# A change to a kernel

A Trainium2 kernel in raw Bass. Each change is traced through the code before it is run; then its result is given, and at the end why.

## The inputs

From the reference program:

~~~python
D_MODEL = 1024
BATCH = 1
SEQ = 256
DEPTH = 2
DEC_BATCH = 1
DEC_SEQ = 256
PAST_LEN = 128
N_EVEN = (DEPTH + 1) // 2
N_ODD = DEPTH // 2
ALPHA = (2.0 * DEPTH) ** 0.25
BETA = (8.0 * DEPTH) ** -0.25
LN_EPS = 1e-5
D_FF = 2816
CONV_W = 4
CONV_PAD_LEFT = 2
ML_WIDTH = D_MODEL
ML_HEADS = 4
ML_DH = ML_WIDTH // ML_HEADS
ML_QKV_BLOCK = 4
ML_NBLK = ML_WIDTH // ML_QKV_BLOCK
ML_CHUNK = 128
LRU_WIDTH = D_MODEL
LRU_BLOCKS = 16
LRU_BDIM = LRU_WIDTH // LRU_BLOCKS
LRU_C = 8.0
HG_HEADS = 8
HG_DH = 128
HG_WIDTH = HG_HEADS * HG_DH
HG_CHUNK = 16
RET_HEADS = 4
RET_DK = 256
RET_DV = 256
RET_QK_WIDTH = RET_HEADS * RET_DK
RET_WIDTH = RET_HEADS * RET_DV
RET_CHUNK = 128
ROPE_BASE = 10000.0
EVEN_SIZES = [ML_WIDTH, ML_WIDTH, LRU_WIDTH, LRU_WIDTH]
ODD_SIZES = [HG_WIDTH] * 5 + [RET_QK_WIDTH, RET_QK_WIDTH, RET_WIDTH, RET_WIDTH]
EVEN_IN = sum(EVEN_SIZES)
ODD_IN = sum(ODD_SIZES)
kernel_name = 'hybrid_bidir_mlstm_rglru_hgrn2_retnet_encoder'
~~~

The reference program's inputs, by name, type and shape:

~~~text
x_prompt: float32 [1, 256, 1024]
x_sample: float32 [1, 256, 1024]
ffn_a_w_in: float32 [2, 1024, 5632]
ffn_a_w_out: float32 [2, 2816, 1024]
ffn_b_w_in: float32 [2, 1024, 5632]
ffn_b_w_out: float32 [2, 2816, 1024]
ln_g: float32 [2, 3, 1024]
ln_b: float32 [2, 3, 1024]
ev_w_in: float32 [1, 1024, 4096]
ev_w_out: float32 [1, 2048, 1024]
ml_conv_w: float32 [1, 4, 1024]
ml_conv_b: float32 [1, 1024]
ml_wq: float32 [1, 256, 4, 4]
ml_wk: float32 [1, 256, 4, 4]
ml_wv: float32 [1, 256, 4, 4]
ml_w_ig: float32 [1, 2, 3072, 4]
ml_b_ig: float32 [1, 2, 4]
ml_w_fg: float32 [1, 2, 3072, 4]
ml_b_fg: float32 [1, 2, 4]
ml_norm_g: float32 [1, 1024]
lru_conv_w: float32 [1, 4, 1024]
lru_conv_b: float32 [1, 1024]
lru_w_a: float32 [1, 2, 16, 64, 64]
lru_b_a: float32 [1, 2, 1024]
lru_w_x: float32 [1, 2, 16, 64, 64]
lru_b_x: float32 [1, 2, 1024]
lru_lambda: float32 [1, 2, 1024]
od_w_in: float32 [1, 1024, 9216]
od_w_out: float32 [1, 2048, 1024]
hg_lb_logits: float32 [2, 1024]
hg_norm_g: float32 [1, 1024]
ret_norm_g: float32 [1, 1024]
~~~

## The kernel

This version passes the check below. Parts that the changes do not touch are left out, as marked.

~~~python
from contextlib import ExitStack
import concourse.bass as bass
import numpy as np
from concourse import mybir
F32 = mybir.dt.float32
F32R = mybir.dt.float32r
U8 = mybir.dt.uint8
ALU = mybir.AluOpType
ACT = mybir.ActivationFunctionType
P = 128
SEQS, L = 2, 256
T = SEQS * L
SB = L // P
NB = SEQS * SB
D = 1024
KD = D // P
FF = 2816
FT = FF // P
KH = FT // 2
DEPTH = 2
ALPHA = (2.0 * DEPTH) ** 0.25
EPS = 1e-5
IN_SLOTS, OUT_SLOTS = 2 * FT, 2 * KD
EV_SLOTS, OD_SLOTS = 5 * KD, 10 * KD
NH = 4
HT = 2
HG = 8
LEVELS = 7
BY_ACT = (0, 2, 4, 6)
BY_DVE = tuple(k for k in range(KD) if k not in BY_ACT)
SUB_POOL = (4, 5, 6, 7)
LOW_DVE = (4, 7)
# ... lines 33 to 38 stand in the diff
                  ("lb", 2 * KD), ("hg_g", KD), ("ret_g", KD)):
    VEC[_name] = sum(n for _, n in VEC.values()), _n
NV = sum(n for _, n in VEC.values())
CON = {}
for _name, _n in (("ident", P), ("mean_d", P), ("mean_256", P), ("ones", P), ("tri", 2 * L), ("bd", 32),
                  ("mean_128", P)):
    CON[_name] = sum(n for _, n in CON.values()), _n
NC = sum(n for _, n in CON.values())
NO = 2 * L + NH * 3 * P
def build(nc, a):
    off = [(nc.sbuf_base + 63) // 64 * 64]
    def at(name, shape, dt, where):
        return nc.alloc_sbuf_tensor_at(name, shape, dt, offset=where)
    def size(shape, dt):
        n = 1
        for s in shape[1:]:
            n *= s
        return (n * (1 if dt == U8 else 4) + 31) // 32 * 32
    def sb(name, shape, dt=F32, area=off):
        t = at("sb_" + name, shape, dt, area[0])
        area[0] += size(shape, dt)
        assert area[0] <= nc.sbuf_usable_end, (name, area[0], nc.sbuf_usable_end)
        return t
    w4 = sb("w4", [P, 3, KD, 4])
    wf = sb("wf", [P, 2, KD, 4, NH])
    off[0] = (off[0] + 511) // 512 * 512
    x = sb("x", [P, KD, T])
    xh = sb("xh", [P, KD, T], F32R)
    xl = sb("xl", [P, KD, T], F32R)
    raw = sb("raw", [P, 2, KH * P])
    wh = sb("wh", [P, 2, KH * P], F32R)
    wl = sb("wl", [P, 2, KH * P], F32R)
    con = sb("con", [P, NC - P])
    mean_r = sb("mean_r", [P, P], F32R)
# ... lines 73 to 79 stand in the diff
    gT = sb("gT", [P, 2, NB, NH])
    odd_area = [off[0]]
# ... lines 82 to 89 stand in the diff
    fa = [free]
    hh = sb("hh", [P, FT, T], F32R, fa)
    hl = sb("hl", [P, FT, T], F32R, fa)
    sg = sb("sg", [P, 2, T], F32, fa)
    hf = sb("hf", [P, 2, T], F32, fa)
    lt = at("sb_lt", [P, 4, T], F32, fa[0] - 4 * T * 4)
# ... lines 96 to 101 stand in the diff
    yB = ma[0]
    yhB = sb("yhB", [P, KD, T], F32R, ma)
    ylB = sb("ylB", [P, KD, T], F32R, ma)
    q_all = at("sb_q_all", [P, KD, T], F32, free)
    k_all = at("sb_k_all", [P, KD, T], F32, free + KD * T * 4)
    tmp = ma[0]
    va = [tmp]
    vT = sb("vT", [P, NB, D], F32, va)
    e0 = [ev_area[0] - 4 * T * 4]
    cc = sb("cc", [P, T], F32, e0)
    cv = sb("cv", [P, SEQS, L], F32, e0)
    gw = sb("gw", [P, 2, P], F32, e0)
    bd = sb("bd", [P, 3, P], F32, e0)
    assert e0[0] <= ev_area[0]
    e1 = [va[0]]
    gf = at("sb_gf", [NH, 2, T], F32, ev_area[0] - 2 * T * 4)
    th = sb("th", [P, 2, 2, T], F32, e1)
    la = sb("la", [P, 2, T], F32, e1)
    lgl = sb("lgl", [P, T], F32, e1)
    e1[0] += 256
    e2 = [e1[0]]
# ... lines 123 to 127 left out
    g1 = sb("g1", [NH, 2, T], F32, e2)
    g2 = sb("g2", [NH, 2, T], F32, e2)
# ... lines 130 to 168 left out
    def vc(name, i, n=1):
        return vec[:, bass.ds(VEC[name][0] + i, n)]
# ... lines 171 to 179 left out
    def spread(ap, B):
        return ap[:, :, :, None].to_broadcast([P, 2, T // (2 * B), B])
    with ExitStack() as ctx:
        ps = ctx.enter_context(nc.psum_tensor("ps", [P, 8, T], F32))
        def sem(name):
            return ctx.enter_context(nc.semaphore("s_" + name))
        const_in, odd_in, out_done = sem("const_in"), sem("odd_in"), sem("out_done")
        x_in = [[sem(f"x_in{q}_{k}") for k in range(0, KD, 2)] for q in range(SEQS)]
        raw_in, bd_in = [sem("raw_in0"), sem("raw_in1")], sem("bd_in")
        hi_done, lo_done, w_used = sem("hi_done"), sem("lo_done"), sem("w_used")
        prep_d, prep_a = sem("prep_d"), sem("prep_a")
        step_done = sem("step_done")
        y_done, mean_mm, sum_done, sq_done = sem("y_done"), sem("mean_mm"), sem("sum_done"), sem("sq_done")
        centre_in, mean_r_in = sem("centre_in"), sem("mean_r_in")
        var_mm, var_in, rstd_done = sem("var_mm"), sem("var_in"), sem("rstd_done")
        half_mm = sem("half_mm")
        msq_done, mean_ev, sub_done, sub_pool = sem("msq_done"), sem("mean_ev"), sem("sub_done"), sem("sub_pool")
        x_dve, x_act, xh_done, xl_pool, xl_dve = (sem(n) for n in ("x_dve", "x_act", "xh_done", "xl_pool", "xl_dve"))
        scaled = sem("scaled")
        silu_done, glu_done, h_done = sem("silu_done"), sem("glu_done"), sem("h_done")
# ... lines 200 to 207 stand in the diff
            sem(n) for n in ("den_mm", "abs_done", "dmax_done", "att_done", "z_done"))
        pv_mm, hv_done, hsq_done = (sem(n) for n in ("pv_mm", "hv_done", "hsq_done"))
        hvar_mm, hvar_in, hrstd_done = sem("hvar_mm"), sem("hvar_in"), sem("hrstd_done")
        mix_done = sem("mix_done")
        lzero, lu_ev, lx_done, lg_mm, gelu_done, lt_done = (
            sem(n) for n in ("lzero", "lu_ev", "lx_done", "lg_mm", "gelu_done", "lt_done"))
        la_done, lw_done, lsq_done, lix_done = (
            sem(n) for n in ("la_done", "lw_done", "lsq_done", "lix_done"))
        a_sig, a_i, a_q, a_kq, a_g, a_vt_mm, a_vt = (
            sem(n) for n in ("a_sig", "a_i", "a_q", "a_kq", "a_g", "a_vt_mm", "a_vt"))
        a_diag_mm, a_diag, a_cp, a_lv_mm, a_up, a_pred = (
            sem(n) for n in ("a_diag_mm", "a_diag", "a_cp", "a_lv_mm", "a_up", "a_pred"))
        a_off_mm, a_off, a_pv, a_sq, a_var, a_vin, a_rstd = (
            sem(n) for n in ("a_off_mm", "a_off", "a_pv", "a_sq", "a_var", "a_vin", "a_rstd"))
        r_q, r_k, rv_ev, rg_ev, rvt_mm, rvt_ev, rqk_mm, ratt_done, rz_ev, rz_done = (
            sem(n) for n in ("r_q", "r_k", "rv_ev", "rg_ev", "rvt_mm", "rvt_ev", "rqk_mm", "ratt_done", "rz_ev",
                             "rz_done"))
        rsq_done = sem("rsq_done")
        kinds = ["ffn", "even", "ffn", "ffn", "odd", "ffn"]
        own = {"ffn": IN_SLOTS, "even": EV_SLOTS, "odd": OD_SLOTS}
# ... lines 228 to 318 left out
        def _(pool):
            pool.sem_inc(lo_done, 2)
            def lo(kt, sl):
                pool.wait_ge(hi_done, sl.n + 3)
                n = kt * P
                pool.tensor_tensor(wl[:, sl.par, 0:n], raw[:, sl.par, 0:n], wh[:, sl.par, 0:n].bitcast(F32),
                                   ALU.subtract).then_inc(lo_done, 1)
# ... lines 326 to 329 left out
                    for j in range(1, 3):
                        lo(kt, Slot(n0, i, 2, j))
                lo(kt, Slot(n0, n // 2 - 1, 2, 1))
                if last:
                    lo(last, Slot(n0, n // 2 - 1, 2, 2))
            def low_of_x(n, q, tiles):
                g = SEQS * n + q
                for k in tiles:
                    pool.wait_ge(xh_done, KD * g + k + 1)
                    if n and k in BY_ACT:
                        pool.wait_ge(x_act, len(BY_ACT) * (g - SEQS) + upto(BY_ACT, k))
                    pool.tensor_tensor(xl[:, k, part(q)], x[:, k, part(q)], xh[:, k, part(q)].bitcast(F32),
                                       ALU.subtract).then_inc(xl_pool, 1)
            def centre(ln):
                pool.wait_ge(mean_ev, ln + 1)
                pool.wait_ge(sq_done, KD * ln + KD - 1)
                for k in SUB_POOL:
                    pool.tensor_tensor(x[:, k, part(0)], x[:, k, part(0)], lt[:, 1, part(0)],
                                       ALU.subtract).then_inc(sub_pool, 1)
            for q in range(SEQS):
                lo(KD, Slot(0, 0, 2, q))
# ... lines 351 to 357 stand in the diff
                if kind == "ffn":
                    los(IN_SLOTS, KD, n0, KH, begun=True)
                    los(OUT_SLOTS, KH, n0 + IN_SLOTS, 0)
                elif kind == "even":
                    los(EV_SLOTS, KD, n0, KD, begun=True)
                    los(KD, KD, n0 + EV_SLOTS, KD if more else 0)
                else:
                    los(OD_SLOTS, KD, n0, KD, begun=True)
                    los(KD, KD, n0 + OD_SLOTS, KD if more else 0)
                centre(st)
                if more:
                    if kind == "ffn":
                        lo(KD, Slot(stages[st + 1][1], 0, 2, 0))
                        low_of_x(st + 1, 0, LOW_POOL[:3])
                    else:
                        low_of_x(st + 1, 0, LOW_POOL[:1])
                    lo(KD, Slot(stages[st + 1][1], 0, 2, 1))
                    low_of_x(st + 1, 0, LOW_POOL[3:] if kind == "ffn" else LOW_POOL[1:])
                    low_of_x(st + 1, 1, LOW_POOL)
        @block.tensor
        def _(pe):
# ... lines 379 to 584 left out
            def even(n0, st, rest):
# ... lines 586 to 598 left out
                def inner(t):
# ... lines 600 to 614 left out
                    mm.then_inc(vt_mm, 1)
# ... lines 616 to 642 left out
                                               q_all[:, HT * h + z, q * L:(q + 1) * L],
                                               start=z == 0, stop=z == HT - 1)
                    mm.then_inc(qk_mm, 1)
                pe.wait_ge(rows_a, 7)
                pe.wait_ge(q_ev, KD)
                pe.wait_ge(k_ev, KD)
                keys_queries(0)
                pe.wait_ge(g_done, 1)
                for d in range(2):
                    for b in range(NB):
                        o = (d * NB + b) * NH
                        mm = pe.transpose(ps[:, 4, o:o + NH], gi[:, d, b * P:(b + 1) * P], ident[0:NH, 0:NH])
                mm.then_inc(gT_mm, 1)
                def early_out(f, ks=None):
                    def y_b(k):
                        if f == 0 and k in (0, KD - 1):
                            pe.wait_ge(mix_done, KD - (k == 0))
                        return yhB[:, k, :]
                    proj(EV_F_BANKS[f], KD, sl(EV_F[f]), y_b, lambda k: ylB[:, k, :], ks=ks)
                pe.wait_ge(vt_ev, KD)
                for h in range(NH):
# ... lines 664 to 683 stand in the diff
                    elif h == 2:
                        pe.wait_ge(z_done, 3)
                        early_out(5)
                    else:
                        pe.wait_ge(z_done, 5)
                        of_x(0, sl(EV_Z[3, 0]))
                    for d, E in enumerate((Ef, Eb)):
                        pe.wait_ge(s_done, 2 * h + d + 1)
                        for q in range(SEQS):
                            pe.matmul(ps[:, 2 + d, q * L:(q + 1) * L], cn("ones"), E[:, q, 0:L], start=True, stop=False)
                            o = q * L + (P if d == 0 else 0)
                            mm = pe.matmul(ps[:, 2 + d, o:o + P], cn("ones"), E[:, q, L:L + P], start=False, stop=True)
                        mm.then_inc(den_mm, 1)
                    if h == 0:
                        early_out(1)
                    elif h == 1:
                        pe.wait_ge(part_in, 3)
                        early_out(4)
                    elif h == 2:
                        pe.wait_ge(z_done, 4)
                        of_x(0, sl(EV_Z[2, 0]))
# ... lines 705 to 915 left out
            for st, (kind, n0, fi) in enumerate(stages):
                if kind == "ffn":
                    ffn_in(fi, n0, st, rest)
                    if st == 0:
                        pe.wait_ge(const_in, 16 * 8)
                        pe.wait_ge(mean_r_in, 1)
# ... lines 922 to 934 left out
                            return y_h[:, k, :]
                        return tile
                    if kind == "even":
                        pe.wait_ge(dmax_done, 2 * NH)
                        pe.wait_ge(part_in, KD - 1)
                    else:
                        pe.wait_ge(hv_done, 2 * NH)
                    rest = out_phase(st, n0 + own[kind], KD, [(y, lambda k: y_l[:, k, :])])
            for k in sorted(rest):
                rest[k]()
        @block.scalar
        def _(act):
            def split(kt, sl):
                act.wait_ge(raw_in[sl.par], 16 * (sl.half + 1))
                act.wait_ge(w_used, sl.n + 1)
                act.activation(wh[:, sl.par, 0:kt * P], raw[:, sl.par, 0:kt * P], ACT.Copy).then_inc(hi_done, 1)
            def ln_and_exp():
                act.preload_act_table_set("natural_log_exp_and_others")
            def used(sl):
                act.wait_ge(w_used, sl.n + 3)
# ... lines 955 to 961 stand in the diff
                act.activation(sp[:, 1, :], sp[:, 1, :], ACT.Exp, scale=-1.0).then_inc(prep_a, 1)
                act.wait_ge(prep_a, 2)
                act.activation(sp[:, 1, :], sp[:, 1, :], ACT.Ln, bias=1.0).then_inc(prep_a, 1)
                act.wait_ge(prep_d, 1)
                act.activation(lb[:, 0:2, :], lb[:, 0:2, :], ACT.Exp).then_inc(prep_a, 1)
            def ffn(fi, n0, nxt, ln):
                def tile(i, b, after, begun=False):
                    if not begun:
                        split(KD, Slot(n0, i, 4, 2 * b + 1))
                    split(after, Slot(n0, i, 4, 2 * b + 2))
                    used(Slot(n0, i, 4, 2 * b))
                    act.wait_ge(glu_done, FT * fi + 2 * i + b + 1)
                    act.activation(sg[:, b, :], ps[:, 2 * b, :], ACT.Silu).then_inc(silu_done, 1)
                tile(0, 0, KD, begun=True)
                tile(0, 1, KD)
                with act.Fori(1, FT // 2 - 1) as i:
                    tile(i, 0, KD)
                    tile(i, 1, KD)
                tile(FT // 2 - 1, 0, KD)
                tile(FT // 2 - 1, 1, KH)
# ... lines 982 to 984 left out
            def out_splits(n0, kt, nxt, ln, n=OUT_SLOTS, begun=1):
                for j in range(begun, 5):
                    split(kt, Slot(n0, 0, 2, j))
                    if j == n // KD + 1:
                        act.wait_ge(y_done, YN * ln + 3)
                        act.activation(xh[:, 0, :], x[:, 0, :], ACT.Copy).then_inc(centre_in, 1)
# ... lines 991 to 996 left out
            def layer_norm(ln, kind):
# ... lines 998 to 1007 left out
                def rstd(q):
                    m = SEQS * ln + q
                    act.wait_ge(rstd_done, 2 * m + 1)
                    act.activation(ps[:, VAR_BANK[q], part(q)], lt[:, 3, part(q)], ACT.Exp, scale=-0.5).then_inc(rstd_done, 1)
                def tile(q, k):
# ... lines 1013 to 1020 left out
                    elif more:
                        act.wait_ge(x_dve, len(BY_DVE) * m + upto(BY_DVE, k))
                        act.activation(h_k, x_k, ACT.Copy).then_inc(xh_done, 1)
# ... lines 1024 to 1027 left out
                act.activation(lt[:, 1, part(0)], ps[:, MEAN_BANK[0], part(0)], ACT.Copy).then_inc(mean_ev, 1)
# ... lines 1029 to 1046 left out
            def head_rstd(c, r):
# ... lines 1048 to 1051 left out
                act.activation(r, r, ACT.Exp, scale=-0.5).then_inc(hrstd_done, 1)
            def even(n0):
                def sl(j):
                    return Slot(n0, 0, 2, j)
                def inner_out(t):
                    act.wait_ge(q_mm, t + 1)
                    act.activation(q_all[:, t, :], ps[:, QKV_BANKS[0], :], ACT.Copy).then_inc(q_ev, 1)
                    act.wait_ge(k_mm, t + 1)
                    act.activation(k_all[:, t, :], ps[:, QKV_BANKS[1], :], ACT.Copy, scale=1.0 / 16.0).then_inc(k_ev, 1)
                    act.wait_ge(vt_mm, t + 1)
                    act.activation(vT[:, :, t * P:(t + 1) * P], blocks(ps[:, QKV_BANKS[2], :]), ACT.Copy).then_inc(vt_ev, 1)
# ... lines 1063 to 1070 left out
                def decay(t):
                    act.wait_ge(lt_done, 4 * t + 2)
                    for d in range(2):
                        act.activation(la[:, d, :], th[:, 0, d, :], ACT.Exp,
# ... lines 1075 to 1081 left out
                def lru_in(t):
# ... lines 1083 to 1087 left out
                    act.activation(lum[:, :, 2:2 + L], seqs(ps[:, 1, :]), ACT.Copy).then_inc(lu_ev, 1)
                lru_in(0)
                for t in range(KD):
# ... lines 1091 to 1096 left out
                    else:
                        act.wait_ge(vt_mm, t)
                        act.wait_ge(c_lin, t)
                    act.activation(um[:, :, 2:2 + L], seqs(ps[:, 0, :]), ACT.Copy).then_inc(u_ev, 1)
# ... lines 1101 to 1125 left out
                        split(KD, sl(ev_g(t) + 2))
                ln_and_exp()
                act.wait_ge(lix_done, KD)
                act.wait_ge(vt_mm, KD)
                for d in range(2):
                    y = 32 * (2 * d + 1)
                    act.activation(gf[:, d, :], ps[y:y + NH, 6, :], ACT.Identity, bias=gb[y:y + NH, 0:1]).then_inc(rows_a, 1)
                act.wait_ge(rows_a, 2)
                act.activation(g1[:], gf[:], ACT.Abs).then_inc(rows_a, 1)
                act.wait_ge(rows_a, 3)
                act.activation(g1[:], g1[:], ACT.Exp, scale=-1.0).then_inc(rows_a, 1)
                act.wait_ge(rows_a, 4)
                act.activation(g2[:], g1[:], ACT.Ln, bias=1.0).then_inc(rows_a, 1)
                for d in range(2):
                    y = 64 * d
                    act.activation(gi[:, d, :], ps[y:y + NH, 6, :], ACT.Identity, bias=gb[y:y + NH, 0:1]).then_inc(rows_a, 1)
                inner_out(KD - 1)
                split(KD, sl(EV_F[0]))
                gelu(KD - 1)
                split(KD, sl(EV_F[1]))
                act.wait_ge(gT_mm, 1)
# ... lines 1147 to 1158 stand in the diff
                slots = {0: (26, 27, 28), 1: (29, 30, 31, 32), 2: (33, 34, 35), 3: (36, 37, 38)}
                for h in range(NH):
                    for d, E in enumerate((Ef, Eb)):
                        act.wait_ge(t_done, 2 * h + d + 1)
                        act.activation(E[:], E[:], ACT.Exp).then_inc(e_done, 1)
                    if h >= 1:
                        act.wait_ge(att_done, h)
                    for d in range(2):
                        act.wait_ge(den_mm, 2 * h + d + 1)
                        act.activation(rec[:, d, :], ps[:, 2 + d, :], ACT.Abs).then_inc(abs_done, 1)
                    split(KD, sl(slots[h][0] + 2))
                    split(KD, sl(slots[h][1] + 2))
                    if h >= 1:
                        head_rstd(h - 1, rs[:])
                    if h >= 2:
                        act.wait_ge(mix_done, KD + h - 1)
                        gate(h, 0)
                        gate(h, 1)
                    split(KD, sl(slots[h][2] + 2))
                    if h == 1:
                        gate(h, 0)
                    act.wait_ge(pv_mm, h + 1)
                    act.activation(q_all[:, HT * h:HT * h + HT, :], ps[:, 2:4, :], ACT.Square).then_inc(hsq_done, 1)
                    act.activation(k_all[:, HT * h:HT * h + HT, :], ps[:, 2:4, :], ACT.Copy).then_inc(hv_done, 1)
# ... lines 1183 to 1188 left out
            def odd(n0):
# ... lines 1190 to 1193 left out
                def value(h):
# ... lines 1195 to 1197 left out
                    act.activation(hi_[:], ps[:, 3, :], ACT.Copy).then_inc(a_i, 1)
# ... lines 1199 to 1218 left out
                def root(h):
# ... lines 1220 to 1222 left out
                    act.activation(hrs[:], hrs[:], ACT.Exp, scale=-0.5).then_inc(a_rstd, 1)
                def mix(h):
# ... lines 1225 to 1227 left out
                    act.activation(hvt[:], blocks(ps[:, 3, :]), ACT.Copy).then_inc(a_vt, 1)
                    for l in range(LEVELS):
# ... lines 1230 to 1236 left out
                        act.activation(halves(KQ_l, 1 << l)[0], halves(Lo[:], 1 << l)[0], ACT.Copy)
                        act.activation(halves(KQ_l, 1 << l)[1], halves(Up[:], 1 << l)[1], ACT.Copy).then_inc(a_cp, 1)
                        if l == 0:
                            ahead(od_slot(h, 0))
                        elif l == 2:
                            ahead(od_slot(h, 1))
                            act.activation(rv[:], ps[:, 4, :], ACT.Copy).then_inc(rv_ev, 1)
# ... lines 1244 to 1247 left out
                        elif l == 4:
                            ahead(od_slot(h, 3))
                            act.activation(gst[:, h, :], ps[:, 3, :], ACT.Copy).then_inc(rg_ev, 1)
                            act.wait_ge(rvt_mm, h + 1)
                            act.activation(vst[:, h, :, :], blocks(ps[:, 4, :]), ACT.Copy).then_inc(rvt_ev, 1)
# ... lines 1253 to 1264 left out
                    act.activation(hat[:, 1, :, :], blocks(ps[:, 5, :]), ACT.Copy).then_inc(a_off, 1)
# ... lines 1266 to 1277 left out
                def ret(r):
# ... lines 1279 to 1287 left out
                    act.activation(rhv[:], o, ACT.Copy).then_inc(hv_done, 1)
# ... lines 1289 to 1297 left out
            for q in range(SEQS):
                for k in range(KD):
                    act.wait_ge(x_in[q][k // 2], 16)
                    act.activation(xh[:, k, part(q)], x[:, k, part(q)], ACT.Copy).then_inc(xh_done, 1)
# ... lines 1302 to 1312 left out
                    out_splits(n0 + OD_SLOTS, KD, more, st, KD, 2)
                layer_norm(st, kind)
        @block.vector
        def _(dve):
            steps = [0]
            def step(ins, n=None):
                steps[0] += 1
                ins.then_inc(step_done, 1)
                dve.wait_ge(step_done, steps[0] + loop[0])
            loop = [0]
            class passes:
                def __init__(self, var, n, per):
                    self.var, self.n, self.per = var, n, per
                def __enter__(self):
                    loop[0], self.at = self.per * self.var, steps[0]
                def __exit__(self, *_):
                    assert steps[0] - self.at == self.per, (steps[0] - self.at, self.per)
                    steps[0] += self.per * (self.n - 1)
                    loop[0] = 0
            def constants():
                dve.wait_ge(const_in, 16 * 8)
# ... lines 1334 to 1339 stand in the diff
                dve.wait_ge(prep_a, 3)
                step(dve.tensor_scalar(sp[:, 2, :], vc("lam", 0, 2 * KD), -1.0, 0.0, ALU.mult, ALU.max))
                step(dve.tensor_tensor(sp[:, 0, :], sp[:, 2, :], sp[:, 1, :], ALU.add))
                dve.tensor_scalar(sp[:, 1, :], sp[:, 0, :], -4.0, None, ALU.mult)
                dve.tensor_scalar(sp[:, 2, :], sp[:, 0, :], 2.0, None, ALU.mult)
                dve.wait_ge(prep_a, 4)
                step(dve.tensor_tensor(lb[:, 2, :], lb[:, 0, :], lb[:, 1, :], ALU.add))
                step(dve.reciprocal(lb[:, 2, :], lb[:, 2, :]))
                step(dve.tensor_tensor(lb[:, 0, :], lb[:, 1, :], lb[:, 2, :], ALU.mult))
                step(dve.tensor_scalar(lb[:, 1, :], lb[:, 0, :], -1.0, 1.0, ALU.mult, ALU.add))
                part_of = (wgr[:, 0, :, :], wgr[:, 1, :, :], wf[:, 1, :, :, :].rearrange("p t y h -> p t (y h)"))
                for j in range(3):
                    step(dve.tensor_tensor(wgp[:], wgs[:, j, :, :, :], w4[:, j, :, None, :].to_broadcast(
                        [P, KD, 4 * NH, 4]), ALU.mult))
                    step(dve.tensor_reduce(part_of[j], wgp[:], mybir.AxisListType.X, ALU.add))
                step(dve.scalar_tensor_tensor(wf[:, 0, :, :, :].rearrange("p t y h -> p t (y h)"), part_of[1], 1.0 / 16.0,
                                              part_of[0], ALU.mult, ALU.add))
            def ffn(fi, n0):
                n_ = FT // 2
                with dve.Fori(0, n_) as i, passes(i, n_, 2):
                    for b in range(2):
# ... lines 1361 to 1368 left out
                        dve.tensor_tensor(hl[:, bass.ds(j, 1), :].rearrange("p a t -> p (a t)"), hf[:, b, :],
                                          hh_j.bitcast(F32), ALU.subtract).then_inc(h_done, 1)
            def residual(ln, n0, per):
# ... lines 1372 to 1384 left out
                dve.tensor_tensor(x[:, 0, :], x[:, 0, :], c, ALU.subtract)
                step(dve.tensor_tensor(x[:, 1, :], x[:, 1, :], c, ALU.subtract))
# ... lines 1387 to 1390 left out
                def from_c(x_k):
                    if per == 2:
                        return dve.scalar_tensor_tensor(x_k, x_k, ALPHA, c, ALU.mult, ALU.subtract)
                    return dve.tensor_tensor(x_k, x_k, c, ALU.subtract)
# ... lines 1395 to 1418 left out
            def layer_norm(ln, kind, slots):
# ... lines 1420 to 1428 left out
                def variance(q):
# ... lines 1430 to 1432 left out
                    dve.scalar_tensor_tensor(lt[:, 3, part(q)], ps[:, VAR_BANK[q], part(q)], EPS, lt[:, 0, part(q)],
                                             ALU.add, ALU.subtract).then_inc(var_in, 1)
                def sub(q, k):
                    x_k = x[:, k, part(q)]
                    dve.tensor_tensor(x_k, x_k, ps[:, MEAN_BANK[q], part(q)], ALU.subtract).then_inc(sub_done, 1)
# ... lines 1438 to 1477 left out
            def low_of_x(n, q, k):
# ... lines 1479 to 1482 left out
                dve.tensor_tensor(xl[:, k, part(q)], x[:, k, part(q)], xh[:, k, part(q)].bitcast(F32),
                                  ALU.subtract).then_inc(xl_dve, 1)
            def head_norm(c, bank, v, r, g, tile, z_, yh, yl):
# ... lines 1486 to 1495 left out
                dve.tensor_tensor(yl[:, bass.ds(tile, HT), :], v, y_h.bitcast(F32),
                                  ALU.subtract).then_inc(mix_done, 1)
# ... lines 1498 to 1512 left out
            def even(n0):
# ... lines 1514 to 1529 left out
                def recurrent_out(t):
# ... lines 1531 to 1534 left out
                    dve.tensor_tensor(ylB[:, t, :], ix[:, 0, :], yhB[:, t, :].bitcast(F32),
                                      ALU.subtract).then_inc(mix_done, 1)
# ... lines 1537 to 1541 left out
                def value_centre(h):
# ... lines 1543 to 1546 left out
                    step(dve.tensor_tensor(v, v, vmean[:, :, None].to_broadcast([P, NB, HT * P]), ALU.subtract))
                lru_conv(0)
                for t in range(KD):
                    if t >= 1:
                        dve.wait_ge(vt_mm, t)
                    for j in range(3):
                        dve.tensor_tensor(bd[:, j, :].rearrange("p (b d) -> p b d", d=4),
                                          w4[:, j, t, None, :].to_broadcast([P, 32, 4]),
                                          cn("bd")[:, :, None].to_broadcast([P, 32, 4]), ALU.mult)
                    dve.tensor_copy(gw[:].rearrange("p c (y n) -> p c y n", y=4)[:, :, :, 0:NH],
                                    wf[:, :, t, :, :]).then_inc(bd_done, 1)
                    if t >= 1:
                        dve.wait_ge(c_done, t)
                    dve.wait_ge(u_ev, t + 1)
                    conv(um, cv, "ml_cw", None, t).then_inc(c_lin, 1)
                    dve.wait_ge(lt_done, 4 * t + 4)
                    dve.wait_ge(lx_done, t + 1)
                    x_ = lx[:].rearrange("p s t -> p (s t)")[:, None, :].to_broadcast([P, 2, T])
                    dve.scalar_tensor_tensor(ix, ix, 1.0, x_, ALU.add, ALU.mult).then_inc(lix_done, 1)
                    if t >= 2 and t % 2 == 0:
                        value_centre(t // 2 - 1)
                    dve.wait_ge(lix_done, t + 1)
                    if t < KD - 1:
                        lru_conv(t + 1)
                    scaled_input(t)
                    scans(t)
                    if t < KD - 1:
                        recurrent_out(t)
                dve.wait_ge(rows_a, 5)
                step(dve.scalar_tensor_tensor(gf[:], gf[:], 0.0, g2[:], ALU.min, ALU.subtract))
                def scan(dst, d0, d1, op0, op1):
                    for q in range(SEQS):
                        for d in range(2):
                            def way(t_):
                                return t_ if d == 0 else t_[:, ::-1]
                            c = slice(q * L, (q + 1) * L)
                            ins = dve.tensor_tensor_scan(way(dst[:, d, c]), d0(d, c, way), way(d1(d, c)), 0.0, op0, op1)
                    return ins
                ones = cn("ones")[0:NH, 0:1].to_broadcast([NH, L])
                step(scan(g2, lambda d, c, way: ones, lambda d, c: gf[:, d, c], ALU.mult, ALU.add))
                dve.wait_ge(rows_a, 7)
# ... lines 1588 to 1596 stand in the diff
                    dve.scalar_tensor_tensor(x[:, f, :], x[:, f, :], ALPHA, ps[:, EV_F_BANKS[f], :], ALU.mult,
                                             ALU.add).then_inc(part_in, 1)
                for h in range(NH):
                    for d, E in enumerate((Ef, Eb)):
                        dve.wait_ge(mb_mm, 2 * h + d + 1)
                        for q in range(SEQS):
                            own_, other = (0, 1) if d == 0 else (1, 0)
                            full, part = gT[:, d, q * SB + own_, h:h + 1], gT[:, d, q * SB + other, h:h + 1]
                            dve.scalar_tensor_tensor(E[:, q, 0:L], ps[:, 2 + d, q * L:(q + 1) * L], full,
                                                     tri[:, d * L:(d + 1) * L], ALU.add, ALU.min)
                            o = q * L + (P if d == 0 else 0)
                            m = 0 if d == 0 else L + P
                            ins = dve.scalar_tensor_tensor(E[:, q, L:L + P], ps[:, 2 + d, o:o + P], part,
# ... lines 1610 to 1615 stand in the diff
                    dve.wait_ge(qk_mm, h + 1)
                    for d, E in enumerate((Ef, Eb)):
                        dve.wait_ge(e_done, 2 * h + d + 1)
                        o1, o2 = (0, L + P) if d == 0 else (L, 0)
                        dve.tensor_tensor(E[:, :, 0:L], E[:, :, 0:L], ps[:, 6:8, o1:o1 + L], ALU.mult)
                        dve.tensor_tensor(E[:, :, L:L + P], E[:, :, L:L + P], ps[:, 6:8, o2:o2 + P],
                                          ALU.mult).then_inc(s_done, 1)
                    if h < NH - 1:
                        early_out((0, 3, 5)[h])
                    for d, E in enumerate((Ef, Eb)):
                        dve.wait_ge(abs_done, 2 * h + d + 1)
                        dve.tensor_tensor(rec[:, d, :], rec[:, d, :], ps[:, 4 + d, :], ALU.max).then_inc(dmax_done, 1)
                        dve.wait_ge(dmax_done, 2 * h + d + 1)
                        step(dve.reciprocal(rec[:, d, :], rec[:, d, :]))
                        r = seqs(rec[:, d, :])
                        if d == 0:
                            dve.tensor_tensor(att[:, :, 0, :], E[:, :, 0:L], r, ALU.mult)
                            step(dve.tensor_tensor(att[:, :, 1, P:L], E[:, :, L:L + P], r[:, :, P:L], ALU.mult))
                        else:
                            dve.tensor_tensor(att[:, :, 1, 0:P], E[:, :, 0:P], r[:, :, 0:P], ALU.mult)
                            dve.tensor_tensor(E[:, :, P:L], E[:, :, P:L], r[:, :, P:L], ALU.mult)
# ... lines 1637 to 1653 left out
            def odd(n0):
# ... lines 1655 to 1674 left out
                def out_of(h):
# ... lines 1676 to 1679 left out
                    dve.tensor_tensor(ylA[:, h, :], ho[:], yhA[:, h, :].bitcast(F32),
                                      ALU.subtract).then_inc(mix_done, 1)
# ... lines 1682 to 1686 left out
                def value_centre(r):
                    for z in range(HT):
                        v = vst[:, HT * r + z, :, :]
                        ins = dve.tensor_tensor(v, v, vmean[:, :, None].to_broadcast([P, NB, P]), ALU.subtract)
                    step(ins)
                def mix(h):
                    def pred(l):
                        dve.wait_ge(a_lv_mm, LEVELS * h + l + 1)
                        dve.copy_predicated(hat[:, 0, :, :], pmask[:, l, None, :].to_broadcast([P, NB, P]),
# ... lines 1696 to 1731 left out
                def rope(r, bank, dst, done, j):
# ... lines 1733 to 1738 left out
                    dve.tensor_tensor(dst[:, r % 2, 0, :], rt[:, 0, :], rt[:, 1, :], ALU.subtract)
# ... lines 1740 to 1791 left out
                    even(n0)
                else:
                    odd(n0)
                residual(st, n0 + own[kind], outs[kind] // KD)
                layer_norm(st, kind, n0 + own[kind] + outs[kind])
def _host_constants():
    s, t = np.arange(P)[:, None], np.arange(P)[None, :]
    con = np.zeros((P, NC), np.float32)
    def put(name, v):
        o, n = CON[name]
        con[:, o:o + n] = v
    put("ident", s == t)
    put("mean_d", 1.0 / D)
    put("mean_256", 1.0 / (HT * P))
    put("mean_128", 1.0 / P)
    put("ones", 1.0)
    tri = np.zeros((P, 2 * L), np.float32)
    tri[:, 0:P][s > t] = -1e30
    tri[:, L + P:][s < t] = -1e30
    put("tri", tri)
    put("bd", np.arange(P)[:, None] // 4 == np.arange(32)[None, :])
# ... lines 1813 to 1821 stand in the diff
    decay = np.zeros((NH, P, 3 * P))
    for h in range(NH):
        def both(diff):
            fwd = np.where(diff >= 0, np.exp(np.minimum(diff * lg[h], 0.0)), 0.0)
            bwd = np.where(diff <= 0, np.exp(np.minimum(-diff * lg[NH - 1 - h], 0.0)), 0.0)
            return (fwd + bwd) / np.sqrt(HT * P)
        decay[h] = np.concatenate([both((t - s) * 1.0 - P), both((t - s) * 1.0), both((t - s) * 1.0 + P)], 1)
    odc = np.concatenate([np.cos(ang), np.sin(ang), decay.transpose(1, 0, 2).reshape(P, -1)], 1).astype(np.float32)
    return con, pmask, sel, odc
def _layout(v):
    def cols(w):
        return np.asarray(w).reshape(-1, P).T
    def slots(w, kh, tiles):
        k, m = w.shape
        w = w.reshape(kh, k // P // kh, P, m // P, P).transpose(3, 0, 2, 1, 4)[tiles]
        return w.reshape(len(tiles) * kh, P, -1)
    v = {k: np.asarray(w) for k, w in v.items()}
    x_in = np.concatenate([v["x_prompt"][0], v["x_sample"][0]], 0).T.reshape(KD, P, T)
    ffn = [(v["ffn_a_w_in"][0], v["ffn_a_w_out"][0]), (v["ffn_b_w_in"][0], v["ffn_b_w_out"][0]),
           (v["ffn_a_w_in"][1], v["ffn_a_w_out"][1]), (v["ffn_b_w_in"][1], v["ffn_b_w_out"][1])]
    pairs = [t for j in range(FT) for t in (j, FT + j)]
# ... lines 1843 to 1848 left out
    ev = np.concatenate([ev[:3 * KD], z[0:2], f[0:5], z[2:4], f[5:6], z[4:8], f[6:8]])
# ... lines 1850 to 1860 left out
    od = np.concatenate([od[:at]] + [w for r in range(NH) for w in (od[at + 4 * r:at + 4 * r + 4], f[2 * r:2 * r + 2])])
    every = list(range(KD))
    con, pmask, sel, odc = _host_constants()
    vec = np.concatenate([cols(v[n]) for n in (
        "ln_g", "ln_b", "ml_conv_w", "ml_conv_b", "ml_norm_g", "lru_conv_w", "lru_conv_b", "lru_b_a", "lru_b_x",
        "lru_lambda", "hg_lb_logits", "hg_norm_g", "ret_norm_g")], 1)
    w4 = np.stack([v[n].reshape(KD, P, 4) for n in ("ml_wq", "ml_wk", "ml_wv")]).transpose(2, 0, 1, 3)
    wg = np.stack([v["ml_w_ig"][0, 0], v["ml_w_fg"][0, 0], v["ml_w_ig"][0, 1], v["ml_w_fg"][0, 1]], 1)
    wg = wg.reshape(3, KD, 32, 1, 4, 4 * NH).repeat(4, 3).reshape(3, KD, P, 4, 4 * NH).transpose(2, 0, 1, 4, 3)
    gb = np.zeros((P, 1), np.float32)
    for y, name in enumerate(("ml_b_ig", "ml_b_fg") * 2):
        gb[32 * y:32 * y + NH, 0] = v[name][0, y // 2]
    lru = np.stack([v["lru_w_a"][0, 0], v["lru_w_a"][0, 1], v["lru_w_x"][0, 0], v["lru_w_x"][0, 1]], 2)
    out = {
        "x_in": x_in, "con": con, "vec": vec, "pmask": pmask, "sel": sel, "odc": odc, "w4": w4,
        "wgs": wg, "gb": gb, "w_lru": lru,
        "w_in": np.concatenate([slots(w, 1, pairs) for w, _ in ffn]),
        "w_out": np.concatenate([slots(w, 2, every) for _, w in ffn]),
# ... lines 1879 to 1881 left out
    return {k: np.ascontiguousarray(w) for k, w in out.items()}
def kernel(**inputs):
# ... lines 1884 to 1893 left out
    return np.ascontiguousarray(y[0:1]), np.ascontiguousarray(y[1:2])
~~~

## The check

Each version is built for the chip and then run in the instruction-level simulator with its race detector on. The run must end, and the outputs must be finite and agree with the reference within bounds. A version can fail by a data race, a semaphore race, a deadlock, NaN or inf, wrong values, a read of memory that it has not written, or a refusal by the build. The simulator fills memory that was never written with NaN and refuses most reads of bytes that still belong to an earlier tile.

## Change 1, to the kernel above

~~~diff
--- before.py
+++ after.py
@@ -33,6 +33,7 @@
 LOW_POOL = tuple(k for k in range(KD) if k not in LOW_DVE)
 YN = KD + 1
 PAD = 3
+LOW = 32
 VEC = {}
 for _name, _n in (("ln_g", 6 * KD), ("ln_b", 6 * KD), ("ml_cw", 4 * KD), ("ml_cb", KD), ("ml_g", KD),
                   ("lru_cw", 4 * KD), ("lru_cb", KD), ("b_a", 2 * KD), ("b_x", 2 * KD), ("lam", 2 * KD),
@@ -73,7 +74,7 @@
     vec = sb("vec", [P, NV])
     pmask = sb("pmask", [P, LEVELS, P], U8)
     gb = sb("gb", [P, 1])
-    sel = sb("sel", [NH, NH, P])
+    sel = sb("sel", [LOW + NH, NH, P], F32R)
     sp = sb("sp", [P, 3, 2 * KD])
     hbias = sb("hbias", [P, 4 * KD])
     lb = sb("lb", [P, 3, KD])
@@ -82,8 +83,8 @@
     odc = sb("odc", [P, NO], F32, odd_area)
     vmean = sb("vmean", [P, NB], F32, odd_area)
     ev_area = [off[0]]
-    negM = sb("negM", [NH, 2, T], F32, ev_area)
-    thr = sb("thr", [NH, 2, T], F32, ev_area)
+    negM = sb("negM", [LOW + NH, 2, T], F32R, ev_area)
+    thr = sb("thr", [LOW + NH, 2, T], F32R, ev_area)
     mask_f = at("sb_mask_f", [P, LEVELS, P], F32, off[0])
     mean_f = at("sb_mean_f", [P, P], F32, off[0] + LEVELS * P * 4)
     free = (max(odd_area[0], ev_area[0]) + 511) // 512 * 512
@@ -96,6 +97,7 @@
     wgs = sb("wgs", [P, 3, KD, 4 * NH, 4], F32, fa)
     wgp = sb("wgp", [P, KD, 4 * NH, 4], F32, fa)
     wgr = sb("wgr", [P, 2, KD, 4 * NH], F32, fa)
+    sel_f = sb("sel_f", [LOW + NH, NH, P], F32, fa)
     ma = [free]
     yhA = sb("yhA", [P, KD, T], F32R, ma)
     ylA = sb("ylA", [P, KD, T], F32R, ma)
@@ -200,8 +202,8 @@
         um_zero, u_ev, c_lin, c_done, bd_done = sem("um_zero"), sem("u_ev"), sem("c_lin"), sem("c_done"), sem("bd_done")
         q_mm, k_mm, q_ev, k_ev = (sem(n) for n in ("q_mm", "k_mm", "q_ev", "k_ev"))
         vt_mm, vt_ev = sem("vt_mm"), sem("vt_ev")
-        rows_a, g_done, marg_done, thr_done, gT_mm, gT_ev = (
-            sem(n) for n in ("rows_a", "g_done", "marg_done", "thr_done", "gT_mm", "gT_ev"))
+        rows_a, g_done, negM_done, marg_done, thr_done, thr_hi, thr_lo, gT_mm, gT_ev = (
+            sem(n) for n in ("rows_a", "g_done", "negM_done", "marg_done", "thr_done", "thr_hi", "thr_lo", "gT_mm", "gT_ev"))
         mb_mm, part_in, qk_mm, t_done, e_done, s_done = (
             sem(n) for n in ("mb_mm", "part_in", "qk_mm", "t_done", "e_done", "s_done"))
         den_mm, abs_done, dmax_done, att_done, z_done = (
@@ -351,7 +353,7 @@
                 low_of_x(0, q, LOW_POOL)
             pool.dma_start(con[:], a["con"][:, 0:NC - P]).then_inc(const_in, 16)
             pool.dma_start(mean_f[:], a["con"][:, NC - P:NC]).then_inc(const_in, 16)
-            for t, name in ((vec, "vec"), (mask_f, "pmask"), (w4, "w4"), (wgs, "wgs"), (gb, "gb"), (sel, "sel")):
+            for t, name in ((vec, "vec"), (mask_f, "pmask"), (w4, "w4"), (wgs, "wgs"), (gb, "gb"), (sel_f, "sel")):
                 pool.dma_start(t[:], a[name]).then_inc(const_in, 16)
             for st, (kind, n0, fi) in enumerate(stages):
                 more = st < len(stages) - 1
@@ -664,20 +666,22 @@
                     if h >= 1:
                         pe.wait_ge(hv_done, h)
                     else:
-                        pe.wait_ge(marg_done, 1)
+                        pe.wait_ge(negM_done, 2)
                         pe.wait_ge(gelu_done, KD)
                     for d in range(2):
                         pe.matmul(ps[:, 2 + d, :], sel[:, h, :], negM[:, d, :], start=True, stop=True).then_inc(mb_mm, 1)
+                    def margin():
+                        for d in range(2):
+                            pe.matmul(ps[:, 4 + d, :], sel[:, h, :], thr[:, d, :], start=True, stop=True)
                     if h >= 1:
                         pe.wait_ge(dmax_done, 2 * h)
-                    else:
-                        pe.wait_ge(thr_done, 1)
-                        pe.wait_ge(gT_ev, 1)
-                    for d in range(2):
-                        pe.matmul(ps[:, 4 + d, :], sel[:, h, :], thr[:, d, :], start=True, stop=True)
+                        margin()
                     if h == 0:
                         pe.wait_ge(z_done, 2)
                         early_out(0)
+                        pe.wait_ge(thr_lo, 1)
+                        pe.wait_ge(gT_ev, 1)
+                        margin()
                     elif h == 1:
                         pe.wait_ge(part_in, 2)
                         early_out(3)
@@ -955,7 +959,8 @@
             def constants():
                 act.wait_ge(const_in, 16 * 8)
                 act.activation(mean_r[:], mean_f[:], ACT.Copy).then_inc(mean_r_in, 1)
-                act.wait_ge(mean_r_in, 1)
+                act.activation(sel[:], sel_f[:], ACT.Copy).then_inc(mean_r_in, 1)
+                act.wait_ge(mean_r_in, 2)
                 lam = vc("lam", 0, 2 * KD)
                 act.activation(sp[:, 1, :], lam, ACT.Abs).then_inc(prep_a, 1)
                 act.wait_ge(prep_a, 1)
@@ -1147,12 +1152,13 @@
                 act.activation(gT[:].rearrange("p d b h -> p (d b h)"), ps[:, 4, 0:2 * NB * NH],
                                ACT.Copy).then_inc(gT_ev, 1)
                 act.wait_ge(marg_done, 1)
-                act.activation(thr[:], g1[:], ACT.Exp).then_inc(thr_done, 1)
+                act.activation(g2[:], g2[:], ACT.Exp).then_inc(thr_done, 1)
+                act.wait_ge(thr_done, 1)
+                act.activation(thr[0:NH, :, :], g2[:], ACT.Copy).then_inc(thr_hi, 1)
                 def gate(h, z):
                     used(sl(EV_Z[h, z]))
                     bank = 1 if (h, z) == (1, 0) else 0 if (h, z) == (1, 1) else z
                     act.activation(zs[h % 2][:, z, :], ps[:, bank, :], ACT.Sigmoid).then_inc(z_done, 1)
-                act.wait_ge(thr_done, 1)
                 gate(0, 0)
                 gate(0, 1)
                 ln_and_exp()
@@ -1334,6 +1340,7 @@
                 l0, l1 = vc("lb", 0, KD), vc("lb", KD, KD)
                 step(dve.tensor_tensor(lb[:, 2, :], l0, l1, ALU.max))
                 dve.tensor_copy(pmask[:], mask_f[:])
+                step(dve.memset(thr[:].bitcast(F32), 0.0))
                 dve.tensor_tensor(lb[:, 0, :], l0, lb[:, 2, :], ALU.subtract)
                 dve.tensor_tensor(lb[:, 1, :], l1, lb[:, 2, :], ALU.subtract).then_inc(prep_d, 1)
                 dve.tensor_scalar(hbias[:], vec[:, bass.ds(VEC["b_a"][0], 4 * KD)], 0.5, None, ALU.mult)
@@ -1588,9 +1595,12 @@
                 dve.tensor_tensor(gi[:], gi[:], g2[:], ALU.subtract).then_inc(g_done, 1)
                 dve.wait_ge(g_done, 1)
                 step(scan(g1, lambda d, c, way: way(gi[:, d, c]), lambda d, c: gi[:, d, c], ALU.max, ALU.max))
-                step(dve.tensor_scalar(negM[:], g1[:], -1.0, None, ALU.mult))
-                step(dve.tensor_tensor(g1[:], negM[:], g2[:], ALU.subtract))
-                dve.tensor_scalar(g1[:], g1[:], 88.0, None, ALU.min).then_inc(marg_done, 1)
+                m_hi, m_lo = negM[0:NH, :, :], negM[LOW:LOW + NH, :, :]
+                dve.tensor_scalar(m_hi, g1[:], -1.0, None, ALU.mult).then_inc(negM_done, 1)
+                dve.wait_ge(negM_done, 1)
+                dve.scalar_tensor_tensor(m_lo, g1[:], -1.0, m_hi.bitcast(F32), ALU.mult, ALU.subtract).then_inc(negM_done, 1)
+                step(dve.scalar_tensor_tensor(g2[:], g1[:], -1.0, g2[:], ALU.mult, ALU.subtract))
+                dve.tensor_scalar(g2[:], g2[:], 88.0, None, ALU.min).then_inc(marg_done, 1)
                 dve.wait_ge(gT_ev, 1)
                 def early_out(f):
                     dve.wait_ge(w_used, Slot(n0, 0, 2, EV_F[f]).n + 3)
@@ -1610,6 +1620,9 @@
                                                            tri[:, m:m + P], ALU.add, ALU.min)
                         ins.then_inc(t_done, 1)
                     if h == 0:
+                        dve.wait_ge(thr_hi, 1)
+                        dve.tensor_tensor(thr[LOW:LOW + NH, :, :], g2[:], thr[0:NH, :, :].bitcast(F32),
+                                          ALU.subtract).then_inc(thr_lo, 1)
                         recurrent_out(KD - 1)
                     else:
                         square_sum(h - 1, q_all[:, HT * (h - 1):HT * h, :])
@@ -1813,9 +1826,9 @@
     pmask = np.zeros((P, LEVELS, P), np.float32)
     for l in range(LEVELS):
         pmask[:, l, :] = (s >> (l + 1) == t >> (l + 1)) & (s >> l != t >> l)
-    sel = np.zeros((NH, NH, P), np.float32)
+    sel = np.zeros((LOW + NH, NH, P), np.float32)
     for h in range(NH):
-        sel[h, h, :] = 1.0
+        sel[h, h, :] = sel[LOW + h, h, :] = 1.0
     half = HT * P // 2
     ang = np.arange(L, dtype=np.float64)[None, :] * 10000.0 ** (-np.arange(half, dtype=np.float64)[:, None] / half)
     lg = np.log(1.0 - 2.0 ** (-5.0 - np.arange(NH, dtype=np.float64)))
~~~

### Trace

**1. Hunks in order.**
- `LOW = 32` is added.
- `sel` becomes `[36, NH, P]` F32R; `negM` and `thr` become `[36, 2, T]` F32R. Bytes per partition stay 2048, 4096 and 4096.
- `sel_f`, 2048 bytes, is appended to `fa`; Pool's DMA for "sel" now targets it.
- Semaphores `negM_done`, `thr_hi`, `thr_lo` are added.
- PE at h = 0 waits `negM_done` 2. The margin matmuls into banks 4 and 5 move behind `early_out(0)`, under `thr_lo` 1 and `gT_ev` 1.
- ACT copies `sel_f` to `sel` with a second `mean_r_in`; it exponentiates `g2` in place and copies to `thr[0:NH]`.
- DVE clears `thr`, writes `m_hi`, `m_lo`, the margin in `g2`, and the low half of `thr`.
- The host sets `sel[LOW + h, h]` too.

**2. Space.** Take the base as 0.
- `w4` 384 + `wf` 1024 = 1408, rounded to 1536.
- x, xh, xl add 49152 (50688); raw, wh, wl add 33792 (84480); `con` 4224 (88704); `mean_r` 512 (89216).
- `vec` has 264 columns, 1056 bytes (90272); `pmask` 896 (91168); `gb` 32; `sel` 2048 (93248); sp, hbias, lb 416 (93664); `gT` 128 (93792).
- `odc` 8192 and `vmean` 32 give 102016, so `free` = 102400.
- `fa`: 90112 + 8192 + 6144 + 2048 + 1024 + 2048 = 109568. The end is 211968.

The Trainium skill's SBUF page gives about 208 KiB usable, 212992, so 1024 bytes remain. The actual `nc.sbuf_base` and `nc.sbuf_usable_end` are not printed. A small base fits.

**3. Who writes rows 4..31 of `negM`?** The matmul now contracts 36 partitions, but DVE writes only 0..3 and 32..35, and no memset of `negM` appears. A NaN there times a zero of `sel` would be NaN. `negM` starts at `off[0]` and is 4096 bytes long. `mask_f` (3584) and `mean_f` (512) are loaded by DMA onto exactly those 4096 bytes on all partitions. Later `e0 = [ev_area[0] - 4 * T * 4]` is again `off[0]`, so `cc` (2048) and `cv` (2048) lie on the same bytes, again on 128 partitions. Every byte has been written with finite data, and `sel` is zero in those rows. The products are zero.

**4. The same for `thr`.** It covers `off[0]` + 4096 to + 8191. `gw` (1024) and `bd` (1536) cover its first 2560 bytes; the last 1536 have no such writer in rows 4..31. `gf` lies there on rows 0..3 only. The line `step(dve.memset(thr[:].bitcast(F32), 0.0))` fills them, and it neither touches `mask_f` nor `mean_f`, which end exactly at + 4096. The later `gw` and `bd` values are finite weights and zeros. In `gw`, the copy writes only `[:, :, :, 0:NH]`, so the other columns are not rewritten by that line, but the memset (or a left-out line) precedes them. The claim holds for every column.

**5. Rows 32..35 of `thr` and `negM` against earlier readers.** These bytes were `cc`, `cv`, `gw`, `bd`; PE reads `cc`, `gw` and `bd` in `inner(7)`. ACT waits `vt_mm` KD before `rows_a`, and DVE waits `rows_a` 5 and 7 before `negM`. The left-out body of `inner` hides the exact read order, but ACT's reading of the gate rows in bank 6 after `vt_mm` fits gate matmuls before that increment. TensorE matmuls complete in program order, as the Trainium skill's TensorE page states. The overwrite is ordered.

**6. `gf` under `thr[0:NH]`.** ACT writes `thr[0:NH]` after `marg_done` 1. DVE's last read of `gf` is the `scan(g2, ...)`, closed by `step`, before `marg_done`. ACT's own `Abs` read was waited through `rows_a` 3. Ordered.

**7. DVE chain.** `m_hi` is written, `negM_done` 1 awaited, then `m_lo` = −g1 − m_hi. Both SBUF inputs start in quadrant 0 and only the output starts at partition 32, so the two-input quadrant hazard does not apply. `g2` = −g1 − g2 under `step`, then min 88 and `marg_done`. The old value was `negM - g2` with `negM` = −g1: the same number. `exp(88)` is about 1.65e38, finite. High plus low with unit selectors restores −g1 and the threshold closely.

**8. ACT chain.** Exp on `g2` increments `thr_done`; ACT waits 1; Copy rounds into `thr[0:NH]` and increments `thr_hi`. DVE at h = 0 waits `thr_hi` 1, subtracts `thr[0:NH]` from `g2` into rows 32..35, and increments `thr_lo`. The two inputs share quadrant 0. PE waits `thr_lo` 1, which follows both halves.

**9. Does `g2` stay alive?** It is now read after the h = 0 writes of `Ef` and `Eb`, and after ACT may have begun the gates into `zs`. The placements of E, `zs` and `rec` are in lines left out. No printed line puts them on `g2`; this stays an open risk.

**10. Deadlock at h = 0.** PE: `negM_done` 2, `mb_mm` 1 and 2, `z_done` 2, `early_out(0)`, `thr_lo`. `early_out(0)` needs `mix_done` 7 for k = 0 and 8 for k = 7; the eighth comes from `recurrent_out(KD - 1)`, which now follows DVE's wait on `thr_hi`. `thr_hi` needs `marg_done`, and `gT_ev` sits before it on ACT, needing `gT_mm`, which PE issued earlier. PE waits for `thr_lo` only after `early_out(0)`. No cycle. For h = 1..3 PE waits `dmax_done` 2h, then `margin()`, with `thr` unchanged.

**11. Banks.** `mb` fills 2 and 3. Could `early_out(0)` meet the moved margin in 4 or 5? Before the change the margin was written first and read at `dmax_done` later, so a shared bank would have destroyed it; after the change they are still apart. Bank 4 held `gT`'s transposes, and `gT_ev` 1 is still awaited.

**12. `sel` and `mean_r_in`.** ACT waits `const_in` 128, eight DMAs of 16, then copies both. PE's `mean_r_in` 1 needs only `mean_r`; ACT is strict FIFO and is the only printed incrementer. For `sel`: ACT waits `mean_r_in` 2 before its first `prep_a`; DVE waits `prep_a` 3 long before `negM_done`; PE waits that. Host shape `[36, 4, 128]` matches `sel_f`. `sel_f` lies past `hf` and the `wg` scratch, clear of the ffn buffers.

**13. Operand types.** Both matmul operands are F32R, K = 36, N = 512, one bank. Values are produced by F32R-typed writes except the leftover rows and the memset through `bitcast(F32)`. Whether the builder objects to an unrounded writer, the Trainium skill does not say.

**14. Weighing.** No printed line gives a fault. The riskiest new access is the 36-row read of `negM` and `thr`, closed by the `cc`/`cv` overlay and the `thr` memset. The remaining risks are the 1 KiB space slack, the life of `g2`, and F32R checks. A pass is expected.

Verdict before the run: it passes the check (chance of passing: 77 in 100).

### Result

The version read memory that it had not written, or went out of bounds.

~~~text
RuntimeError: Attempt to read data for sbuf tensor sb_negM_69 (id: 26) accessed memory that's potentially conflicting with
  - sb_cc_89 (line 52, 
~~~

## Trying a fix

The message, cut after "line 52,", refuses a read of sb_negM_69 because bytes in it belong to sb_cc_89. negM starts at off[0]. e0 starts at ev_area[0] - 4 * T * 4, again off[0], so cc and cv cover its 4096 bytes on 128 partitions and are written later. DVE then writes only rows 0..3 and 32..35. The new shape [LOW + NH, 2, T] makes the mb matmul read rows 4..31 too, still cc's and cv's. thr has the same slip: its memset in constants() runs before gw and bd are written over it. The repair tried here writes all 36 rows of both after the last use of cc, cv, gw, bd and gf. Directly before m_hi, rows_a 7 has been waited and the gf scan is stepped; a clear of thr while gf is still to be read would lose it.

~~~diff
--- before.py
+++ after.py
@@ -1341,5 +1341,4 @@
                 step(dve.tensor_tensor(lb[:, 2, :], l0, l1, ALU.max))
                 dve.tensor_copy(pmask[:], mask_f[:])
-                step(dve.memset(thr[:].bitcast(F32), 0.0))
                 dve.tensor_tensor(lb[:, 0, :], l0, lb[:, 2, :], ALU.subtract)
                 dve.tensor_tensor(lb[:, 1, :], l1, lb[:, 2, :], ALU.subtract).then_inc(prep_d, 1)
@@ -1596,4 +1595,6 @@
                 dve.wait_ge(g_done, 1)
                 step(scan(g1, lambda d, c, way: way(gi[:, d, c]), lambda d, c: gi[:, d, c], ALU.max, ALU.max))
+                step(dve.memset(negM[:].bitcast(F32), 0.0))
+                step(dve.memset(thr[:].bitcast(F32), 0.0))
                 m_hi, m_lo = negM[0:NH, :, :], negM[LOW:LOW + NH, :, :]
                 dve.tensor_scalar(m_hi, g1[:], -1.0, None, ALU.mult).then_inc(negM_done, 1)
~~~

Both 36-row reads now meet bytes last written through negM and thr. The stepped memsets precede negM_done and marg_done, which order the later writes and matmuls. rows_a 5 and 7 follow ACT's wait for vt_mm KD, so PE is likely done with cc, gw and bd. No space or outside count changes. The main remaining risk is g2, whose longer life may meet an unprinted overlay of E, rec or zs. A pass is the likelier outcome. Chance of passing: 82 in 100.

The patched version passed the check.

The run confirms that clearing all 36 rows of `negM` and `thr` directly before `m_hi` removes the refusal; the patched version was not run on a chip. The patch keeps the whole split. By the printed code it only satisfies the check: it turns finite leftovers that `sel` multiplies by zero into zeros, so the matmuls' sums should stay the same. Both clears stand before `negM_done`, though `thr` needs its own only before ACT's copy. Neither clear was tested alone. That PE is done with `cc`, `gw` and `bd` rests partly on left-out lines.

## Why change 1 failed

The deciding rule is the check's own: it refuses most reads of bytes that still belong to an earlier tile, this matmul's among them. Before the change, `negM` and `thr` had the shape `[NH, 2, T]` and were written whole before their matmuls, which protected the reads.

In the printed code `sel` is zero in rows 4..31, so finite leftovers add nothing and a chip would probably return right values; not run.

The trace in hindsight. Step 3 went wrong. It found the overlay and closed it with "Every byte has been written with finite data". That tests for NaN only, and assumes that any earlier write makes a byte readable. The stated check also refuses most reads of bytes that still belong to an earlier tile, and `cc = sb("cc", [P, T], F32, e0)` beside the two partial writes `m_hi` and `m_lo` showed it.

Step 4 repeats the error. It relied on a clear in `constants()`, which comes before the even stage writes `gw` and `bd`. Without a later clear, a second refusal at `margin()` is likely; not run. The patched version clears both tensors after those writes, directly before `m_hi`.

Step 14's "No printed line gives a fault" is therefore false, and it names the overlay as what closes the 36-row read, though the overlay is what the message reports.

To carry over. When a tensor that shares bytes with an earlier one gains padding that an instruction reads, check that every padding byte it reads is written under the new name after the old tensor's last write; finite leftovers times zero do not satisfy this check.
